# A change to a kernel

A Trainium2 kernel in raw Bass. Each change is traced through the code before it is run; then its result is given, and at the end why.

## The inputs

From the reference program:

~~~python
D_MODEL = 1024
BATCH = 1
SEQ = 128
DEPTH = 1
DEC_BATCH = 1
DEC_SEQ = 1024
PAST_LEN = 128
GRID_W = 64
H_A = 8
DK_A = 128
DV_A = 128
D_QK = H_A * DK_A
D_VA = H_A * DV_A
CHUNK = 64
CONV_K = 4
CONV_PAD_L = 2
D_B = 1024
NB_B = 8
BW_B = D_B // NB_B
LRU_C = 8.0
EPS = 1e-6
OFF_QKV = 2 * D_QK + D_VA
OFF_ZA = OFF_QKV + D_VA
OFF_XB = OFF_ZA + D_B
OFF_ZB = OFF_XB + D_B
IN_COLS = OFF_ZB + 4 * H_A
kernel_name = 'hybrid_gdn_rglru_prefix_diffusion_step'
~~~

The reference program's inputs, by name, type and shape:

~~~text
x_prompt: float32 [1, 128, 1024]
x_sample: float32 [1, 1024, 1024]
state_a_fwd: float32 [1, 1, 8, 128, 128]
state_a_bwd: float32 [1, 1, 8, 128, 128]
state_b_fwd: float32 [1, 1, 1024]
state_b_bwd: float32 [1, 1, 1024]
c: float32 [1, 1024]
c_ctx: float32 [1024]
norm_w: float32 [1, 1024]
w_mod: float32 [1, 1024, 3072]
b_mod: float32 [1, 3072]
w_in: float32 [1, 1024, 6176]
conv_a_w: float32 [1, 4, 3072]
conv_a_b: float32 [1, 3072]
a_log_fwd: float32 [1, 8]
dt_bias_fwd: float32 [1, 8]
a_log_bwd: float32 [1, 8]
dt_bias_bwd: float32 [1, 8]
onorm_a_w: float32 [1, 128]
conv_b_w: float32 [1, 4, 1024]
conv_b_b: float32 [1, 1024]
lru_wa_fwd: float32 [1, 8, 128, 128]
lru_ba_fwd: float32 [1, 1024]
lru_wx_fwd: float32 [1, 8, 128, 128]
lru_bx_fwd: float32 [1, 1024]
lru_lambda_fwd: float32 [1, 1024]
lru_wa_bwd: float32 [1, 8, 128, 128]
lru_ba_bwd: float32 [1, 1024]
lru_wx_bwd: float32 [1, 8, 128, 128]
lru_bx_bwd: float32 [1, 1024]
lru_lambda_bwd: float32 [1, 1024]
w_proj_a: float32 [1, 1024, 1024]
w_proj_b: float32 [1, 1024, 1024]
w_gate: float32 [1, 1024, 2048]
b_gate: float32 [1, 2048]
w_out: float32 [1, 1024, 1024]
final_norm_w: float32 [1024]
~~~

## The kernel

This version passes the check below. Parts that the changes do not touch are left out, as marked.

~~~python
from contextlib import ExitStack
import concourse.bass as bass
import numpy as np
from concourse import mybir
F32 = mybir.dt.float32
F32R = mybir.dt.float32r
ALU = mybir.AluOpType
ACT = mybir.ActivationFunctionType
AX = mybir.AxisListType
P = 128
D = 1024
KT = D // P
H = 8
# ... lines 14 to 17 left out
NG = NT // TG
# ... lines 19 to 27 left out
CONV = RAW - GAP
# ... lines 29 to 35 left out
PB_GATE = PB + 88
# ... lines 37 to 52 left out
        sb = lambda name, shape, dt=F32: ctx.enter_context(nc.sbuf_tensor(name, shape, dt))
# ... lines 54 to 62 left out
    def column(self, kind, h, d, t):
        return self.gates[:, kind, d, h, t:t + 1]
class Shared:
# ... lines 66 to 71 stand in the diff
            pass
        self.dt = sb("d_dt", [P, NI, P])
        flat = self.dt[:, :, :].rearrange("p t c -> p (t c)")
# ... lines 75 to 77 left out
def bc(ap, n):
    return ap.unsqueeze(1).broadcast_to([P, n, P])
def cols(ap, n):
    return ap.unsqueeze(2).broadcast_to([P, n, P])
def v3(ap):
    return ap.rearrange("p (j c) -> p j c", c=P)
def split_product(pe, out, hi, lo, rhi, rlo, k, last, stop=True):
# ... lines 85 to 100 left out
def gate_weights_in(sp, A, W, i):
    for k, name in enumerate(("lru_wa_fwd", "lru_wx_fwd", "lru_wa_bwd", "lru_wx_bwd")):
        sp.dma_start(W.gw[:, k, :], A[name][0, i]).then_inc(W.sems["gw_in"], 16)
def front_stage(nc, R, A, oa, rows, decay_rows, gate_rows, W):
    with ExitStack() as ctx:
        sb = lambda name, shape, dt=F32: ctx.enter_context(nc.sbuf_tensor(name, shape, dt))
# ... lines 107 to 110 left out
        B = 32
        Q = P // B
# ... lines 113 to 115 left out
        k2 = sb("d_k", [P, 2, CONV])
        q2 = sb("d_q", [P, CONV])
        v2 = sb("d_v", [P, CONV])
        row2 = sb("d_row2", [P, RAW])
        cb_ = sb("d_cb", [P, CONV])
# ... lines 121 to 133 left out
        x = (flat_of(w1)[:, 0:D], flat_of(w1)[:, D:2 * D], flat_of(w2)[:, 0:D], flat_of(w2)[:, D:2 * D])
        xn = (flat_of(dt)[:, 0:D], flat_of(dt)[:, D:2 * D])
# ... lines 136 to 141 left out
        graw = qgf[:, 896:1184].rearrange("p (t n) -> p t n", t=NT)
        gam = qgf[:, 1184:1328].rearrange("p (d h t) -> p d h t", d=DIRS, h=H)
        gx = qgf[:, 1328:1472].rearrange("p (t d h) -> p t d h", t=NT, d=DIRS)
# ... lines 145 to 152 stand in the diff
        sct = sb("silu_c_tanh", [P, 2 * KT])
        craw = sb("c_cols", [P, 2, KT])
        gain = sb("gain", [P, 2, KT])
# ... lines 156 to 175 left out
        bank = [ctx.enter_context(nc.psum_tensor(f"db{i}", [P, 512], F32)) for i in range(8)]
# ... lines 177 to 183 left out
        NF = NG + 1
# ... lines 185 to 188 left out
        S = {n: sem("d_" + n) for n in (
            "w_in", "w_hi", "w_lo",  "proj_mm", "proj_out", "clear", "taps", "tap0", "silu", "sq_q", "ssq_mm", "ssq",
            "kt", "ssk", "kn", "ssk4", "nc", "root", "kk", "u", "bf", "bb", "bin", "uz", "x_set", "t1", "t2",
            "w1d", "w1p", "w2c", "w2p", "w_lod", "tz", "vt_mm", "vt", "kq_mm", "kqt", "mt", "mt_out", "it", "it_out", "eg_in0", "eg_in1",
            "qg", "gr_in", "dsel", "dexp", "st_in", "p1", "vnu", "p2", "vk", "vn", "p3", "st", "st0", "ov",
            "consts_in", "rows_in", "small_in", "rows_zero", "c_in", "c_t", "c_done", "sil_c_t", "silu_c", "ident_in", "wm0", "wm1",
# ... lines 195 to 198 left out
        S["oa_store"], S["st_store"] = W.sems["oa_store"], W.sems["st_store"]
# ... lines 200 to 222 left out
        PRE, PERW = 3, 4
        X1 = PRE + PERW * (H - 1) + 3
        STEPS = NT
        block_of = lambda h, c: PRE + PERW * h + (c if h < H - 1 or c < 2 else 2)
# ... lines 227 to 251 left out
        def mod_rows(i):
            return slice(i * B, i * B + 2)
        def mod_bank(half_):
# ... lines 255 to 260 stand in the diff
            def load(j):
                if j:
                    low_done(sp, j - 1)
                sp.dma_start(wst[:, :, :], w_in[:, :, column_of[j]:column_of[j] + P]).then_inc(S["w_in"], 16)
            def decay_in(h):
                for d in range(DIRS):
                    src = decay_rows[GR_NEGCUM * DIRS + d, h * NT:(h + 1) * NT, :].rearrange("t p -> (t p)").unsqueeze(0)
                    sp.dma_start(dt[:, d * NT:(d + 1) * NT, :].rearrange("p t c -> p (t c)"),
                                 src.broadcast_to([P, NT * P])).then_inc(S["gr_in"], 16)
            def state_in(h):
                if h:
                    sp.wait_ge(S["ov"], h * STEPS * DIRS)
                for d, name in enumerate(("state_a_fwd", "state_a_bwd")):
                    sp.dma_start(state[:, d, :], A[name][0, 0, h]).then_inc(S["st_in"], 16)
            def store_branch(h):
                sp.wait_ge(S["fin"], (h + 1) * NF)
# ... lines 277 to 292 left out
            for t in range(KT):
# ... lines 294 to 302 left out
                elif t == 4:
                    sp.dma_start(wg, A["w_in"][0, :, 6 * D:6 * D + 4 * H].rearrange("(k p) n -> p k n", p=P)
                                 ).then_inc(S["wg_in"], 16)
            load(1)
# ... lines 307 to 310 left out
            load(2)
            load(3)
            sp.wait_ge(S["dec_copy"], 1)
# ... lines 314 to 346 stand in the diff
                    load(block_of(h, 3))
                sp.wait_ge(S["t2"], h + 1)
                sp.wait_ge(S["t1"], h + 1)
                for d in (1, 0):
                    if d == 0:
                        sp.wait_ge(S["w2c"], (h + 1) * 4)
                        sp.wait_ge(S["w2p"], (h + 1) * 4)
                    src = decay_rows[GR_EXPCUM * DIRS + d, h * NT + 1:(h + 1) * NT, :].rearrange("t p -> (t p)")
                    sp.dma_start(qg[:, d, 1:NT, :].rearrange("p t c -> p (t c)"),
                                 src.unsqueeze(0).broadcast_to([P, LAT])).then_inc(S[f"eg_in{d}"], 16)
                if not last:
                    sp.wait_ge(S["kqt"], (h + 1) * NG * DIRS)
                    decay_in(h + 1)
# ... lines 360 to 366 stand in the diff
                    sp.dma_start(W.wst[:, 1], A["w_gate"][0].rearrange("(k p) n -> p k n", p=P)[:, :, 0:P]
                                 ).then_inc(W.sems["w_in0"], 16)
# ... lines 369 to 383 stand in the diff
            pool.wait_ge(S["clear"], 2)
            for t in range(NT):
                pool.wait_ge(S["x_sq"], t + 1)
                pool.tensor_scalar(ms[:, t:t + 1], ss[:, t:t + 1], 1.0 / D, EPS, ALU.mult, ALU.add).then_inc(S["x_ms"], 1)
# ... lines 388 to 405 left out
            def set_identity(h):
                if h:
                    pool.wait_ge(S["ov"], h * STEPS * DIRS)
# ... lines 409 to 427 left out
            for h in range(H):
                last = h == H - 1
# ... lines 430 to 437 left out
                low(block_of(h, 1))
                pool.wait_ge(S["bf"], (h + 1) * Q)
                pool.wait_ge(S["bb"], (h + 1) * Q)
                low_done(pool, block_of(h, 1))
                pool.wait_ge(S["ro"], h)
                for b in range(Q):
# ... lines 444 to 449 stand in the diff
                    pool.tensor_copy(dst[bs, ns, bs], src_[bs, :].rearrange("p (b n) -> p n b", n=B)[:, ns, :]
                                     ).then_inc(S[sem], 1)
                fwd, bwd = slice(0, NT), slice(NT, NI)
                block(w2, amat, "w2p", 2, fwd)
                block(w2, amat, "w2p", 3, fwd)
                pool.wait_ge(S["t1"], h + 1)
                block(w1, temp, "w1p", 3, bwd)
                block(w1, temp, "w1p", 3, fwd)
                block(w1, temp, "w1p", 2, fwd)
                block(w2, amat, "w2p", 2, bwd)
                block(w1, temp, "w1p", 1, fwd)
                block(w2, amat, "w2p", 3, bwd)
                block(w1, temp, "w1p", 0, fwd)
                if not last:
                    select_decays(h + 1)
                    pool.wait_ge(S["w1d"], (h + 1) * 2)
# ... lines 466 to 471 stand in the diff
        def front_scalar(act):
            def high(j):
                act.wait_ge(S["w_in"], 16 * j + 16)
                if j >= 2:
                    act.wait_ge(S["proj_mm"], (j - 1) * NG)
                act.activation(whi[:, j % 2], wst[:, :, :], ACT.Copy).then_inc(S["w_hi"], 1)
            def evac(j, g, dst):
                gi = j * NG + g
                act.wait_ge(S["proj_mm"], gi + 1)
                for at, lo, hi in spans(g):
                    ins = act.activation(dst[:, at:at + hi - lo], proj_bank(gi)[:, lo:hi], ACT.Copy)
                ins.then_inc(S["proj_out"], 1)
            def evac_lru(j, g, q):
                gi = j * NG + g
                act.wait_ge(S["proj_mm"], gi + 1)
                evacuate_lru(act, rows, bank[6 + gi % 2], q).then_inc(S["proj_out"], 1)
            def next_key(h, g):
                if g == 0:
                    act.wait_ge(S["taps"], order(h, 1) + 1)
# ... lines 491 to 494 left out
            def next_value(h, g):
                if g == 0:
                    act.wait_ge(S["taps"], 3 * h + 3)
# ... lines 498 to 501 left out
            def next_query(h, g):
                if h == H - 1:
                    return
                if g == 0:
                    act.wait_ge(S["fin"], h * NF)
                evac(block_of(h, 2), g, row_of(h, 2))
            def z_out(h, g):
                if g == 0:
                    if h < H - 1:
                        act.wait_ge(S["taps"], 3 * h + 4)
                    else:
                        act.wait_ge(S["fin"], h * NF)
                evac(block_of(h, 3), g, row_of(h, 3))
            def first_tap(h, s):
                dst, c, src = (k2[:, h % 2, :], v2[:, :], q2[:, :])[s], QKV[s], row_of(h - 1, s)
                par = lambda a: R.par[:, PA_CONV + (a * 3 + c) * H + h:PA_CONV + (a * 3 + c) * H + h + 1]
                act.wait_ge(S["proj_out"], (block_of(h - 1, s) + 1) * NG)
                if s == 0 and h >= 2:
                    act.wait_ge(S["ov"], (h - 1) * STEPS * DIRS)
                elif s == 1:
                    act.wait_ge(S["vt_mm"], h * NG)
# ... lines 523 to 526 left out
            def silu(h, s):
                act.wait_ge(S["taps"], order(h, s) + 1)
                dst = (k2[:, h % 2, :], v2[:, :], q2[:, :])[s]
                act.activation(dst, dst, ACT.Silu).then_inc(S["silu"], 1)
            def silu_value(h, half):
                cs = (slice(0, HALF_ROW), slice(HALF_ROW, CONV))[half]
                act.wait_ge(S["taps"], order(h, 1) + 1)
# ... lines 534 to 536 left out
            def square_q(h):
                act.wait_ge(S["silu"], order(h, 2) + 1)
                act.activation(cb_[:, :], q2[:, :], ACT.Square).then_inc(S["sq_q"], 1)
# ... lines 540 to 634 left out
            for h in range(H):
                last = h == H - 1
# ... lines 637 to 659 left out
                if h:
                    act.wait_ge(S["w1d"], h * 2)
                    act.wait_ge(S["w1p"], h * 5)
                for b in range(Q):
                    bs = slice(b * B, (b + 1) * B)
                    act.activation(temp[bs, :].rearrange("p (b n) -> p n b", n=B)[:, NT:NI, :], umat[bs, NT:NI, bs],
                                   ACT.Copy).then_inc(S["bb"], 1)
                if h:
                    branch_scale(h - 1)
                def values(g):
                    act.wait_ge(S["vt_mm"], h * NG + g + 1)
# ... lines 671 to 684 left out
                if not last:
                    first_tap(h + 1, 0)
                    high(block_of(h, 2))
                for g in range(NG):
                    next_value(h, g)
                if not last:
                    first_tap(h + 1, 1)
# ... lines 692 to 697 stand in the diff
                    act.activation(w2[bs, ns, bs], amat[bs, :].rearrange("p (b n) -> p n b", n=B)[:, ns, :], ACT.Copy
                                   ).then_inc(S["w2c"], 1)
                first_block(0, slice(0, NT))
                first_block(1, slice(0, NT))
                act.wait_ge(S["t1"], h + 1)
                act.activation(w1[2 * B:3 * B, NT:NI, 2 * B:3 * B],
# ... lines 704 to 709 stand in the diff
                                   ).then_inc(S["mt_out"], 1)
                first_block(1, slice(NT, NI))
                next_query(h, 2)
                def back_out(level):
                    width = level * B
                    for p, (t0, t1) in reversed(tuple(enumerate(back_parts(level)))):
                        for d in range(DIRS if level < 3 else 1):
                            row0, at = back_row(level, d), back_at(level, d, p)
# ... lines 718 to 720 left out
                            act.activation((w1, w2)[d][row0:row0 + B, d * NT + t0:d * NT + t1, col:col + width],
                                           back_bank(level, d, p)[at:at + B, 0:(t1 - t0) * width].rearrange(
# ... lines 723 to 729 stand in the diff
                        t = step_tile(s, d)
                        if s < STEPS - 1:
                            act.wait_ge(S["vk"], (h * (STEPS - 1) + s) * DIRS + d + 1)
                        else:
                            act.wait_ge(S["p2"], (h * STEPS + s) * DIRS + d + 1)
                        if s or h:
                            act.wait_ge(S["ov"], (h * STEPS + s - 1) * DIRS + d + 1)
                        act.activation(vn[:, d, :], bank[3 + 2 * d][:, 0:P], ACT.Copy, scale=ncol[:, d, t:t + 1]
                                       ).then_inc(S["vn"], 1)
                    if s == 0:
                        for d in range(DIRS):
                            act.wait_ge(S["p3"], h * (STEPS - 1) * DIRS + d + 1)
                            if h:
                                act.wait_ge(S["st_store"], h * 16 * DIRS)
# ... lines 744 to 751 stand in the diff
                        elif s == 1:
                            silu(h + 1, 0)
                        elif s == 7:
                            silu_value(h + 1, 0)
                        elif s == 8:
# ... lines 757 to 766 stand in the diff
            act.wait_ge(S["xtaps"], 1)
            for g in range(2):
                evac_lru(X1, g, g)
        def front_tensor(pe):
            ident = R.ident[:, 0:P]
            ones = R.ident[:, P:P + 1]
            def project(j, g, ks=range(KT)):
                gi = j * NG + g
                if ks[0] == 0:
                    if g == 0:
                        low_done(pe, j)
                    if gi > 2 * NG:
                        pe.wait_ge(S["proj_out"], gi - 1)
                ts = slice(g * GW, (g + 1) * GW)
                for k in ks:
                    mm = split_product(pe, proj_bank(gi)[:, 0:GW], whi[:, j % 2, k, :], wlo[:, j % 2, k, :],
                                       R.hhi[:, k, ts], R.hlo[:, k, ts], k, k == KT - 1)
                if ks[-1] == KT - 1:
                    mm.then_inc(S["proj_mm"], 1)
# ... lines 786 to 876 left out
            pe.wait_ge(S["proj_out"], NG + 1)
# ... lines 878 to 885 left out
            for h in range(H):
                last = h == H - 1
# ... lines 888 to 909 left out
                turned(bank[4], value, 0).then_inc(S["vt_mm"], 1)
# ... lines 911 to 913 left out
                turned(bank[5], value, 1).then_inc(S["vt_mm"], 1)
                pe.wait_ge(S["u"], h * 2 * NG + 4)
                turned(bank[2], value, 2).then_inc(S["vt_mm"], 1)
# ... lines 917 to 930 left out
                for t in range(NT):
                    for b in range(Q):
                        mm = pe.matmul(bank[2][b * B:(b + 1) * B, 3 * P + t:3 * P + t + 1],
                                       cb_[:, tile_at(t) + b * B:tile_at(t) + (b + 1) * B], ones, start=True, stop=True)
                mm.then_inc(S["ssq_mm"], 1)
                project(block_of(h, 1), 2)
                if not last:
# ... lines 938 to 957 stand in the diff
                pe.wait_ge(S["w2c"], h * 4 + 2)
                pe.wait_ge(S["w2p"], h * 4 + 2)
                pe.wait_ge(S["w1d"], (h + 1) * 2)
                pe.wait_ge(S["w1c"], h + 1)
                pe.wait_ge(S["w1p"], h * 5 + 1)
                for g in range(NG):
                    for t in range(TG * g, TG * (g + 1)):
                        for b in range(Q):
                            bs = slice(b * B, (b + 1) * B)
# ... lines 967 to 973 left out
                def back(level):
                    width = level * B
                    parts = back_parts(level)
                    for i in range(max(t1 - t0 for t0, t1 in parts)):
                        for p, (t0, t1) in enumerate(parts):
                            if t0 + i >= t1:
                                continue
                            for d in range(DIRS):
                                t, row0, at = t0 + i, back_row(level, d), back_at(level, d, p)
                                col = (4 - level) * B if d == 0 else 0
                                ks = slice(0, P) if level == 3 else (slice(P // 2, P), slice(0, P // 2))[d]
                                mm = pe.matmul(back_bank(level, d, p)[at:at + B, i * width:(i + 1) * width],
                                               umat[ks, t, row0:row0 + B], vinv(d, t)[ks, col:col + width],
# ... lines 987 to 994 stand in the diff
                pe.wait_ge(S["w1p"], h * 5 + 2)
                pe.wait_ge(S["w2c"], h * 4 + 3)
                back(1)
                fill(2)
# ... lines 999 to 1001 left out
                pe.wait_ge(S["w1p"], h * 5 + 3)
# ... lines 1003 to 1006 left out
                pe.wait_ge(S["w1p"], h * 5 + 4)
                pe.wait_ge(S["w2p"], h * 4 + 3)
                back(3)
                fill(4)
                def outputs(s):
                    for d in range(DIRS):
                        t = step_tile(s, d)
                        pe.wait_ge(S["vn"], (h * STEPS + s) * DIRS + d + 1)
                        at = bank[0][:, 0:P] if t == 0 else bank[(t - 1) // 4][:, (t - 1) % 4 * P:((t - 1) % 4 + 1) * P]
# ... lines 1016 to 1020 left out
                pe.wait_ge(S["w1p"], (h + 1) * 5)
                pe.wait_ge(S["w2p"], (h + 1) * 4)
                for s in range(STEPS):
                    if s:
# ... lines 1025 to 1027 left out
                        for d in range(DIRS):
                            t = step_tile(s, d)
                            if s > 1:
                                pe.wait_ge(S["st"], (h * (STEPS - 2) + s - 2) * DIRS + d + 1)
# ... lines 1032 to 1038 stand in the diff
                            pe.wait_ge(S["vnu"], (h * (STEPS - 1) + s - 1) * DIRS + d + 1)
                            pe.wait_ge(S["vn"], (h * STEPS + s - 1) * DIRS + d + 1)
                        elif d == 0:
                            pe.wait_ge(S["vt"], (h + 1) * NG)
# ... lines 1043 to 1049 stand in the diff
                            pe.wait_ge(S["o0"], h + 1)
                        for d in range(DIRS):
                            t = step_tile(s, d)
                            pe.matmul(bank[(t - 1) // 4][:, (t - 1) % 4 * P:((t - 1) % 4 + 1) * P], qg[:, d, t, :],
                                      state[:, d, :], start=(s == 1), stop=False, skip_group_check=True)
                    if s < STEPS - 1:
                        for d in range(DIRS):
                            t = step_tile(s, d)
                            pe.wait_ge(S["vk"], (h * (STEPS - 1) + s) * DIRS + d + 1)
# ... lines 1059 to 1066 stand in the diff
            n_own = [0]
            def link(ins):
                n_own[0] += 1
                ins.then_inc(S["own"], 1)
                dve.wait_ge(S["own"], n_own[0])
            def conv(h, s, taps):
                dst, c, src = (k2[:, h % 2, :], v2[:, :], q2[:, :])[s], QKV[s], row_of(h - 1, s)
                par = lambda a: R.par[:, PA_CONV + (a * 3 + c) * H + h:PA_CONV + (a * 3 + c) * H + h + 1]
                j = order(0, s) if h == 0 else block_of(h - 1, s)
                for a in taps:
                    if a == 1 and h:
                        dve.wait_ge(S["tap0"], 3 * (h - 1) + s + 1)
                    if a == 0:
                        dve.wait_ge(S["proj_out"], (j + 1) * NG)
# ... lines 1081 to 1086 left out
                    else:
                        ins.then_inc(S["taps"], 1)
            def value_tap(h, a, half):
# ... lines 1090 to 1099 left out
                elif half:
                    ins.then_inc(S["taps"], 1)
            def lru_tap(a):
                par = lambda at: R.par[:, PB_LRU + at * H:PB_LRU + at * H + 1]
                if a == 0:
                    dve.wait_ge(S["proj_out"], (block_of(H - 1, 0) + 1) * NG)
# ... lines 1106 to 1117 left out
            def branch_out(h, g):
                dve.wait_ge(S["z2"], h + 1)
                dve.wait_ge(S["ot"], h * NG + g + 1)
                for at, lo, hi in spans(g):
                    dve.scalar_tensor_tensor(out=cc[:, g * GW + lo:g * GW + hi], in0=bank[(3, 0, 1)[g]][:, lo:hi],
                                             scalar=R.par[:, PB_ONORM:PB_ONORM + 1], in1=row_of(h, 3)[:, at:at + hi - lo],
                                             op0=ALU.mult, op1=ALU.mult).then_inc(S["fin"], 1)
# ... lines 1125 to 1240 left out
            for h in range(H):
                last = h == H - 1
# ... lines 1243 to 1270 left out
                if h:
                    dve.wait_ge(S["w1p"], h * 5)
# ... lines 1273 to 1278 left out
                dve.wait_ge(S["bf"], (h + 1) * Q)
                dve.wait_ge(S["bb"], (h + 1) * Q)
                dve.wait_ge(S["tz"], h + 1)
                if h:
                    dve.wait_ge(S["ov"], h * STEPS * DIRS)
# ... lines 1284 to 1305 left out
                for b in range(2):
                    bs = slice(b * B, (b + 1) * B)
# ... lines 1308 to 1311 left out
                for g in range(NG):
                    dve.wait_ge(S["kq_mm"], h * NG + g + 1)
                    for d in range(DIRS):
                        ts = slice(d * NT + TG * g, d * NT + TG * (g + 1))
# ... lines 1316 to 1328 stand in the diff
                    for a in range(TAPS):
                        lru_tap(a)
# ... lines 1331 to 1336 left out
                for p, (t0, t1) in reversed(tuple(enumerate(back_parts(3)))):
                    row0, at, width = back_row(3, 1), back_at(3, 1, p), 3 * B
# ... lines 1339 to 1343 left out
                for s in range(STEPS):
                    if s:
                        for d in range(DIRS):
                            t = step_tile(s, d)
                            dve.wait_ge(S["p1"], (h * (STEPS - 1) + s - 1) * DIRS + d + 1)
# ... lines 1349 to 1351 left out
                    if s < STEPS - 1:
                        for d in range(DIRS):
                            t = step_tile(s, d)
                            dve.wait_ge(S["p2"], (h * STEPS + s) * DIRS + d + 1)
                            if s:
                                dve.wait_ge(S["p3"], (h * (STEPS - 1) + s - 1) * DIRS + d + 1)
                            dve.tensor_scalar(vk[:, d, :], bank[3 + 2 * d][:, 0:P], nrest[:, d, t:t + 1], None, ALU.mult
                                              ).then_inc(S["vk"], 1)
                        if s:
                            for d in range(DIRS):
                                t = step_tile(s, d)
                                dve.wait_ge(S["p3"], (h * (STEPS - 1) + s) * DIRS + d + 1)
# ... lines 1364 to 1375 left out
        return S, X1 * NG + 2, sems, (front_sync, front_gpsimd, front_scalar, front_tensor, front_vector)
def tail_stage(nc, R, A, oa, ob, gb, gate_rows, rows, W, F, x1_out):
    with ExitStack() as ctx:
        sb = lambda name, shape, dt=F32: ctx.enter_context(nc.sbuf_tensor(name, shape, dt))
# ... lines 1380 to 1412 left out
        bank = [ctx.enter_context(nc.psum_tensor(f"mb{i}", [P, 512], F32)) for i in range(8)]
# ... lines 1414 to 1420 left out
        HALF = D // 2
# ... lines 1422 to 1425 left out
        S = {n: sem("t_" + n) for n in (
            "mm", "xz_out", "gate", "gate_t", "fold", "nb", "scaled", "gb_out0", "gb_out1", "o_in0", "o_in1", "o_in2",
            "x_in0", "x_in1", "store0", "store1", "x1_mm", "gate_mm", "o_mm", "own", "fin")}
# ... lines 1429 to 1500 left out
        def tail_sync(sp):
            def load(j):
                if j >= 2:
                    sp.wait_ge(S["w_lo"], was["w_lo"] + j - 1)
                sp.dma_start(wst[:, slot(j), :, :], source(stream[j])).then_inc(S[f"w_in{j % 2}"], 16)
# ... lines 1506 to 1581 left out
            for t in range(NT + 1):
# ... lines 1583 to 1589 left out
                if t == NT:
                    last = A["y_sample"][0, (NT - 2) * P:(NT - 1) * P, :]
# ... lines 1592 to 1602 left out
        def tail_gpsimd(pool):
# ... lines 1604 to 1610 left out
            for t in range(NT):
# ... lines 1612 to 1616 left out
                pool.tensor_scalar(ms[:, c], ss[:, c], 1.0 / D, EPS, ALU.mult, ALU.add).then_inc(S["ms"], 1)
                pool.wait_ge(S["ms"], was["ms"] + t + 1)
                if t >= 2:
                    pool.wait_ge(S["fin"], t - 1)
                pool.tensor_tensor(rs[:, c], ms[:, c], mhalf[:, :], ALU.pow).then_inc(S["rs"], 1)
        def tail_scalar(act):
            def high(item):
                j = place[item]
                act.wait_ge(S[f"w_in{j % 2}"], 16 * (j // 2 + 1))
                if item == 1:
                    act.wait_ge(S["x1_mm"], 1)
                elif 2 <= item < NB:
                    act.wait_ge(S["mm"], (item - 1) * NG)
                elif item == NB:
                    act.wait_ge(S["store"], was["store"] + 16 * H)
                    act.wait_ge(S["gb_out0"], 16 * KT // 2)
                    act.wait_ge(S["gb_out1"], 16 * KT // 2)
                elif item >= NB + KT - 2:
                    act.wait_ge(S["mm"], (item - KT + 1) * NG)
                act.activation(whi_of(item), wst[:, slot(j)], ACT.Copy).then_inc(S["w_hi"], 1)
            def evac(p, g):
                kind, i = blocks[p]
                act.wait_ge(S["mm"], p * NG + g + 1)
                if kind == "x":
                    if g == 0:
                        act.wait_ge(S["taps"], was["taps"] + i - 1)
# ... lines 1643 to 1647 left out
                elif kind == "g":
# ... lines 1649 to 1652 left out
                    at = PB_GATE + br * KT + m
                    act.activation(dst, bank_of(p, g)[:, 0:GW], ACT.Tanh, scale=0.5,
                                   bias=R.par[:, at:at + 1]).then_inc(S["gate"], 1)
# ... lines 1656 to 1660 left out
            def branch_high(n):
# ... lines 1662 to 1666 left out
                act.activation(R.hhi[:, n % KT, :], ost[n % NO], ACT.Copy).then_inc(S["o_hi"], 1)
            def row_high(i):
                if i:
                    act.wait_ge(S["taps"], was["taps"] + i)
                else:
                    act.wait_ge(S["st_store"], 16 * DIRS * H)
                act.activation(xch, xc, ACT.Copy).then_inc(S["xc_hi"], 1)
            def gate_high(i):
                if i:
                    act.wait_ge(S["taps"], was["taps"] + i)
                else:
                    act.wait_ge(F["ot"], H * NG)
                act.wait_ge(S["gw_in"], i * 64 + 64)
                act.activation(gwh[:, :, :], gw[:, :, :], ACT.Copy).then_inc(S["gw_hi"], 1)
# ... lines 1681 to 1687 stand in the diff
            z_tanh(0)
            high(1)
            for i in range(H):
# ... lines 1691 to 1693 left out
                for n in range(NGATE):
                    kind, g = n % 4, n // 4
                    act.wait_ge(S["gate_mm"], i * NGATE + n + 1)
                    at, width = groups[g]
# ... lines 1698 to 1736 left out
            for p in range(FIRST_A, NB):
# ... lines 1738 to 1743 left out
                if p == NB - 1:
                    for k in range(KT - 1):
                        act.wait_ge(S["tile"], was["tile"] + 2 * (KT - 1) + k + 1)
                        act.wait_ge(S["mix"], was["mix"] + (k + 1) * NG)
                        act.activation(R.hhi[:, k, :], mixed[:, k, :], ACT.Copy).then_inc(S["mix_hi"], 1)
# ... lines 1749 to 1752 left out
            act.activation(R.hhi[:, KT - 1, :], mixed[:, KT - 1, :], ACT.Copy).then_inc(S["mix_hi"], 1)
# ... lines 1754 to 1764 left out
            for n in range(2):
                ns = slice(n * HALF, (n + 1) * HALF)
# ... lines 1767 to 1772 left out
        def tail_tensor(pe):
# ... lines 1774 to 1780 left out
            def project(p):
                pe.wait_ge(S["w_lo"], was["w_lo"] + place[p] + 1)
                groups = [(g, (k,)) for k in range(KT) for g in range(NG)] if p in by_channel else [
                    (g, range(KT)) for g in range(NG)]
                for g, ks in groups:
                    if ks[0] == 0:
                        free(bank_of(p, g))
                    if g == 0 and p in (FIRST_A, FIRST_B):
                        pe.wait_ge(S["o_lo"], was["o_lo"] + (p == FIRST_B) * KT + ks[0] + 1)
                    for k in ks:
                        mm = product(p, g, k)
                    if ks[-1] == KT - 1:
                        mm.then_inc(S["mm"], 1)
                        used[bank_of(p, g).name] = (out_sem(p), out_count(p, g))
                    elif p in (FIRST_A - 1, FIRST_B - 1, NB - 1) and g == NG - 1:
                        mm.then_inc(S["tile"], 1)
# ... lines 1797 to 1802 left out
            for i in range(H):
                pe.wait_ge(S["xc_lo"], was["xc_lo"] + i + 1)
                pe.wait_ge(S["gw_lo"], was["gw_lo"] + i + 1)
                for n in range(NGATE):
                    kind, g = n % 4, n // 4
                    at, width = groups[g]
# ... lines 1809 to 1824 left out
            def output(idx, k):
                t, n = divmod(idx, 2)
                ts, ns = slice(t * P, (t + 1) * P), slice(n * HALF, (n + 1) * HALF)
# ... lines 1828 to 1842 left out
        def tail_vector(dve):
# ... lines 1844 to 1962 left out
            for t in range(NT - 1):
                if t >= 2:
                    dve.wait_ge(S[f"store{t % 2}"], 16 * (t // 2))
                for n in range(2):
                    ns = slice(n * HALF, (n + 1) * HALF)
# ... lines 1968 to 1979 left out
            for n in range(2):
                ns = slice(n * HALF, (n + 1) * HALF)
# ... lines 1982 to 1985 left out
                dve.tensor_tensor(y[:, t % 2, ns], y[:, t % 2, ns], x[:, t % 2, ns], ALU.add).then_inc(S["y_end"], 1)
            dve.wait_ge(S["rs"], was["rs"] + NT)
            for n in range(2):
                ns = slice(n * HALF, (n + 1) * HALF)
                dve.scalar_tensor_tensor(out=y[:, t % 2, ns], in0=y[:, t % 2, ns], scalar=rs[:, t % 2:t % 2 + 1],
                                         in1=fw[:, ns], op0=ALU.mult, op1=ALU.mult).then_inc(S["fin_end"], 1)
        return sems, (tail_sync, tail_gpsimd, tail_scalar, tail_tensor, tail_vector)
def build(nc, A):
    oa = nc.dram_tensor("branch_a", (D, TOK), F32, kind="Internal").ap()
    ob = nc.dram_tensor("branch_b", (D, TOK), F32, kind="Internal").ap()
    gb = nc.dram_tensor("merge_gates_b", (D, TOK), F32, kind="Internal").ap()
    decay_rows = nc.dram_tensor("decay_rows", (2 * DIRS, HT, P), F32, kind="Internal").ap()
    gate_rows = nc.dram_tensor("gate_rows", (2, D), F32, kind="Internal").ap()
    with ExitStack() as ctx:
        R = Resident(nc, ctx)
        rows = ctx.enter_context(nc.sbuf_tensor("padded_rows", [P, 2, RAW], F32))
        W = Shared(nc, ctx)
        F, x1_out, front_sems, front = front_stage(nc, R, A, oa, rows, decay_rows, gate_rows, W)
        tail_sems, tail = tail_stage(nc, R, A, oa, ob, gb, gate_rows, rows, W, F, x1_out)
# ... lines 2005 to 2027 left out
_INS = ["x_prompt", "x_sample", "state_a_fwd", "state_a_bwd", "state_b_fwd", "state_b_bwd", "c", "c_ctx", "norm_w",
        "w_mod", "b_mod", "w_in", "conv_a_w", "conv_a_b", "a_log_fwd", "dt_bias_fwd", "a_log_bwd", "dt_bias_bwd",
# ... lines 2030 to 2032 left out
_OUTS = [("y_prompt", (1, CTX, D)), ("y_sample", (1, LAT, D)), ("new_af", (1, 1, H, P, P)), ("new_ab", (1, 1, H, P, P)),
         ("new_bf", (1, 1, D)), ("new_bb", (1, 1, D))]
# ... lines 2035 to 2041 stand in the diff
        arrays[f"in_{name}"] = a
        args[name] = nc.dram_tensor(f"in_{name}", a.shape, mybir.dt.from_np(a.dtype), kind="ExternalInput").ap()
# ... lines 2044 to 2050 left out
~~~

## The check

Each version is built for the chip and then run in the instruction-level simulator with its race detector on. The run must end, and the outputs must be finite and agree with the reference within bounds. A version can fail by a data race, a semaphore race, a deadlock, NaN or inf, wrong values, a read of memory that it has not written, or a refusal by the build. The simulator fills memory that was never written with NaN and refuses most reads of bytes that still belong to an earlier tile.

## Change 1, to the kernel above

~~~diff
--- before.py
+++ after.py
@@ -66,6 +66,9 @@
     def __init__(self, nc, ctx):
         sb = lambda name, shape, dt=F32: ctx.enter_context(nc.sbuf_tensor(name, shape, dt))
         self.wst = sb("w", [P, 2, KT, P])
+        self.third = sb("w_mod_third", [P, 3, D])
+        self.third_b = sb("b_mod_third", [P, D // 4])
+        self.third_row = sb("mod_third", [P, D // 4])
         self.whi = sb("w_hi", [P, 2, KT, P], F32R)
         self.wlo = sb("w_lo", [P, 2, KT, P], F32R)
         with nc.sbuf_tensor("o_w_hi4", [P, D], F32R) as self.hi4, nc.sbuf_tensor("o_w_lo4", [P, D], F32R) as self.lo4:
@@ -145,8 +148,9 @@
         gu, gw, gl, gr, gt = (qgf[:, 1472 + 144 * i:1616 + 144 * i] for i in range(5))
         temp = W.wst[:, 1].rearrange("p k n -> p (k n)")
         wmod = (flat_of(kn)[:, 0:D], flat_of(vt)[:, 0:D], temp[:, 0:D], cb_[:, 0:D])
-        wlast = (k2[:, 0, 0:D], v2[:, 0:D], cb_[:, 0:D])
-        NL = len(wlast)
+        wlast = (*(W.third[:, n, :] for n in range(3)), k2[:, 0, 0:D], v2[:, 0:D], cb_[:, 0:D],
+                 W.third[:, 0, :], W.third[:, 1, :])
+        NL = 3
         modrow = k2[0:2, :, :].rearrange("p a c -> p (a c)")
         crow = v2[0:2 * KT, 0:P]
         sc = sb("silu_c", [P, 2, KT])
@@ -255,6 +259,8 @@
             return bank[(5, 1)[half_]]
         def gate_parts(t):
             return bank[0][:, t * 8 * H:(t + 1) * 8 * H] if t < NT - 1 else bank[5][:, 0:8 * H]
+        def gl_rows(n):
+            return slice(n * B, n * B + 2)
         def mt_bank(n):
             return bank[(0, 1, 3)[n % NG]]
         def front_sync(sp):
@@ -314,33 +320,41 @@
             sp.dma_start(decay_rows.rearrange("a r p -> r a p"), dec_rows).then_inc(S["dec_out"], 16)
             sp.wait_ge(S["dec_out"], 16)
             decay_in(0)
-            def gate_rows_in(ks):
-                for k in ks:
-                    if k == 0:
-                        sp.wait_ge(S["taps"], 3 * H)
-                    elif k == 1:
-                        sp.wait_ge(S["vt_mm"], H * NG)
-                    elif k == 2:
-                        sp.wait_ge(S["ssq_mm"], H)
-                    else:
-                        sp.wait_ge(S["gl_mm"], k - NL + 1)
-                    sp.dma_start(wlast[k % NL], A["w_mod"][0, k * P:(k + 1) * P, 2 * D:3 * D]
-                                 ).then_inc(S[f"gl_in{k % NL}"], 16)
+            def third_in(k):
+                if k == 3:
+                    sp.wait_ge(S["taps"], 3 * H)
+                elif k == 4:
+                    sp.wait_ge(S["vt_mm"], H * NG)
+                elif k == 5:
+                    sp.wait_ge(S["ssq_mm"], H)
+                elif k > 5:
+                    sp.wait_ge(S["gl_mm"], k - 5)
+                    sp.wait_ge(S[f"gl_in{k % NL}"], 32)
+                sp.dma_start(wlast[k], A["w_mod"][0, k * P:(k + 1) * P, 2 * D:3 * D]).then_inc(S[f"gl_in{k % NL}"], 16)
+            def third_bias_in():
+                for i in range(Q):
+                    at = 2 * D + i * D // 4
+                    sp.dma_start(W.third_b[gl_rows(i), :], A["b_mod"][0:1, at:at + D // 4].broadcast_to([2, D // 4])
+                                 ).then_inc(S["gl_bias"], 16)
             for h in range(H):
                 last = h == H - 1
                 state_in(h)
                 load(block_of(h, 1))
                 if not last:
                     load(block_of(h, 2))
+                if h == H - 2:
+                    for k in range(3):
+                        third_in(k)
+                    third_bias_in()
                 if last:
-                    gate_rows_in((0, 1))
+                    third_in(3)
+                    third_in(4)
                     load(block_of(h, 3))
-                    gate_rows_in((2,))
+                    third_in(5)
                     store_branch(h - 1)
-                    gate_rows_in(range(3, KT))
-                    sp.wait_ge(S["gl_mm"], 6)
-                    sp.dma_start(wlast[2][0:2, :], A["b_mod"][0:1, 2 * D:3 * D].broadcast_to([2, D])
-                                 ).then_inc(S["gl_bias"], 16)
+                    third_in(6)
+                    third_in(7)
+                    load(X1)
                 else:
                     if h:
                         store_branch(h - 1)
@@ -360,7 +374,6 @@
                 if not last:
                     load(block_of(h + 1, 0))
                 else:
-                    load(X1)
                     sp.wait_ge(S["w1d"], H * 2)
                     sp.wait_ge(S["w1p"], H * 5)
                     sp.wait_ge(S["w1c"], H)
@@ -369,15 +382,18 @@
                     sp.wait_ge(S["kqt"], H * NG * DIRS)
                     gate_weights_in(sp, A, W, 0)
                     sp.wait_ge(S["gl_row"], 2)
-                    sp.dma_start(gate_rows, wlast[0][0:2, :]).then_inc(S["gl_out"], 16)
+                    for i in range(Q):
+                        sp.dma_start(gate_rows[:, i * D // 4:(i + 1) * D // 4], W.third_row[gl_rows(i), :]
+                                     ).then_inc(S["gl_out"], 16)
                 sp.wait_ge(S["st0"], (h + 1) * DIRS)
                 for d, name in enumerate(("new_af", "new_ab")):
                     sp.dma_start(A[name][0, 0, h], state0[:, d, :]).then_inc(S["st_store"], 16)
             low_done(sp, X1)
             sp.dma_start(W.wst[:, 0], w_in[:, :, 5 * D + P:5 * D + 2 * P]).then_inc(W.sems["w_in1"], 16)
             store_branch(H - 1)
-            sp.wait_ge(S["gl_out"], 16)
+            sp.wait_ge(S["gl_out"], 16 * Q)
         def front_gpsimd(pool):
+            pool.memset(W.third_b[:, :], 0.0)
             pool.memset(rows_in_, 0.0).then_inc(S["rows_zero"], 1)
             pool.memset(half[:, 0, :], -0.5).then_inc(S["clear"], 1)
             pool.memset(half[:, 1, :], 0.5).then_inc(S["clear"], 1)
@@ -444,6 +460,11 @@
                     bs = slice(b * B, (b + 1) * B)
                     pool.memset(umat[bs, :, bs], 0.0).then_inc(S["uz"], 1)
                 pool.wait_ge(S["uz"], (h + 1) * Q)
+                if last:
+                    pool.wait_ge(S["gl_bias"], 16 * Q)
+                    pool.wait_ge(S["gl_row"], 1)
+                    pool.tensor_tensor(W.third_row[:, :], W.third_row[:, :], W.third_b[:, :], ALU.add).then_inc(S["gl_row"], 1)
+                    pool.wait_ge(S["gl_row"], 2)
                 pool.wait_ge(S["t2"], h + 1)
                 def block(dst, src_, sem, b, ns):
                     bs = slice(b * B, (b + 1) * B)
@@ -466,6 +487,8 @@
                     clear_tail(h + 1)
                     low(block_of(h + 1, 0))
                 else:
+                    pool.wait_ge(S["w1p"], H * 5)
+                    pool.wait_ge(S["w2p"], H * 4)
                     low(X1)
             pool.wait_ge(S["osum"], H)
             pool.tensor_tensor(ro[:, :], osum[:, :], half[:, 0, :], ALU.pow).then_inc(S["ro"], 1)
@@ -692,6 +715,10 @@
                 high(block_of(h, 3))
                 next_query(h, 0)
                 next_query(h, 1)
+                if last:
+                    act.wait_ge(S["gl_mm"], KT)
+                    act.activation(W.third_row[:, :], bank[3][:, 0:D // 4], ACT.Copy).then_inc(S["gl_row"], 1)
+                    z_out(h, 0)
                 act.wait_ge(S["t2"], h + 1)
                 def first_block(b, ns):
                     bs = slice(b * B, (b + 1) * B)
@@ -704,6 +731,8 @@
                                temp[2 * B:3 * B, :].rearrange("p (b n) -> p n b", n=B)[:, NT:NI, :], ACT.Copy
                                ).then_inc(S["w1c"], 1)
                 first_block(0, slice(NT, NI))
+                if last:
+                    high(X1)
                 for g in range(NG):
                     act.wait_ge(S["mt"], h * NG + g + 1)
                     act.activation(umat[:, TG * g:TG * (g + 1), :], v3(mt_bank(g)[:, 0:GW]), ACT.Copy
@@ -723,7 +752,7 @@
                                                "p (t c) -> p t c", c=width), ACT.Copy).then_inc(S["it_out"], 1)
                 back_out(1)
                 back_out(2)
-                z_out(h, 0)
+                z_out(h, 1 if last else 0)
                 back_out(3)
                 for s in range(STEPS):
                     for d in range(DIRS):
@@ -744,8 +773,8 @@
                             act.activation(state0[:, d, :], bank[2 + 2 * d][:, P:2 * P], ACT.Copy).then_inc(S["st0"], 1)
                         act.wait_ge(S["ov"], (h * STEPS + 1) * DIRS)
                         act.activation(kacc[:, 0, :], bank[0][:, 0:P], ACT.Copy).then_inc(S["o0"], 1)
-                    if s == (0 if last else 4):
-                        high(X1 if last else block_of(h + 1, 0))
+                    if s == 4 and not last:
+                        high(block_of(h + 1, 0))
                     if not last:
                         if s == 0:
                             first_tap(h + 1, 2)
@@ -757,10 +786,8 @@
                             silu_value(h + 1, 1)
                         for n in range(*((0, 0), (0, 0), (0, 2), (2, 7), (7, 8), (8, 14), (14, NI), (0, 0), (0, 0))[s]):
                             decays(h + 1, n)
-                    if s == STEPS // 2:
-                        z_out(h, 1)
-                    elif last and s == STEPS - 1:
-                        z_out(h, 2)
+                    if s == (1 if last else STEPS // 2):
+                        z_out(h, 2 if last else 1)
             branch_sums(H - 1)
             z_silu(H - 1)
             branch_scale(H - 1)
@@ -938,20 +965,39 @@
                     for g in range(NG):
                         project(block_of(h, 2), g)
                 else:
-                    pe.wait_ge(S["proj_out"], block_of(h, 3) * NG)
-                    for k in range(KT):
+                    pe.wait_ge(S["fin"], h * NF)
+                    def third(k):
                         pe.wait_ge(S[f"gl_in{k % NL}"], 16 * (k // NL + 1))
-                        for n in range(2):
-                            mm = pe.matmul(bank[6 + n][0:2, :], sc[:, :, k], wlast[k % NL][:, n * 512:(n + 1) * 512],
+                        for i in range(Q):
+                            mm = pe.matmul(bank[3][gl_rows(i), 0:D // 4], sc[:, :, k], wlast[k][:, i * D // 4:(i + 1) * D // 4],
                                            start=(k == 0), stop=(k == KT - 1))
                         mm.then_inc(S["gl_mm"], 1)
+                    for k in range(6):
+                        third(k)
                 units = [(g, k) for g in range(NG) for k in range(KT)]
-                shares = (0, 8, 2, 2, 1, 1, 1, 1, 2, 1, 1, 2, 1, 1) if last else (2, 2, 2, 3, 1, 3, 2, 2, 2, 1, 1, 1, 1, 1)
+                lru_units = [(g, k) for g in range(2) for k in range(KT)]
+                shares = (16, 2, 2, 2, 2) if last else (4, 2, 2, 3, 2, 2, 2, 1, 1, 1, 1, 1, 1, 1)
+                lru_shares = (2, 2, 2, 2, 2, 2, 2, 1, 1)
                 def fill(n):
                     first = sum(shares[:n])
                     for g, k in units[first:first + shares[n]]:
                         project(block_of(h, 3), g, (k,))
-                fill(0)
+                def scan_fill(s):
+                    if not last:
+                        return fill(5 + s)
+                    first = sum(lru_shares[:s])
+                    for g, k in lru_units[first:first + lru_shares[s]]:
+                        project(X1, g, (k,))
+                if last:
+                    for g, k in units[0:6]:
+                        project(block_of(h, 3), g, (k,))
+                    third(6)
+                    third(7)
+                    for g, k in units[6:16]:
+                        project(block_of(h, 3), g, (k,))
+                    pe.wait_ge(S["gl_row"], 1)
+                else:
+                    fill(0)
                 pe.wait_ge(S["uz"], (h + 1) * Q)
                 if h:
                     pe.wait_ge(S["fin"], h * NF)
@@ -987,8 +1033,6 @@
                                                start=True, stop=True)
                                 if t == t1 - 1:
                                     mm.then_inc(S["it"], 1)
-                if last:
-                    pe.wait_ge(S["gl_row"], 2)
                 fill(1)
                 pe.wait_ge(S["mt_out"], (h + 1) * NG)
                 pe.wait_ge(S["kqt"], h * NG * DIRS + 2 * DIRS)
@@ -1032,7 +1076,7 @@
                             pe.matmul(bank[2 + 2 * d][:, 0:P], key(t), state[:, d, :], start=True, stop=True
                                       ).then_inc(S["p1"], 1)
                     if s:
-                        fill(5 + s)
+                        scan_fill(s)
                     for d in range(DIRS):
                         t = step_tile(s, d)
                         if s:
@@ -1043,7 +1087,7 @@
                         pe.matmul(bank[3 + 2 * d][:, 0:P], vinv(d, t), vnu[:, d, :] if s else vt[:, t, :],
                                   start=True, stop=True).then_inc(S["p2"], 1)
                     if s == 0:
-                        fill(5 + s)
+                        scan_fill(s)
                     else:
                         if s == 1:
                             pe.wait_ge(S["qg"], (h + 1) * DIRS)
@@ -1059,8 +1103,6 @@
                             pe.matmul(bank[2 + 2 * d][:, P:2 * P], kn[:, t, :], vk[:, d, :], start=True, stop=True
                                       ).then_inc(S["p3"], 1)
                     outputs(s)
-            for g in range(2):
-                project(X1, g)
             for g, b in enumerate((3, 0, 1)):
                 branch_turned(H - 1, g, bank[b])
         def front_vector(dve):
@@ -1316,13 +1358,6 @@
                         dve.tensor_tensor(kq[:, ts, :], v3(bank[(4, 5, 2)[g]][:, 0:GW]), dt[:, ts, :], ALU.mult
                                           ).then_inc(S["kqt"], 1)
                 query_norms(h)
-                if last:
-                    dve.wait_ge(S["gl_mm"], KT)
-                    dve.wait_ge(S["gl_bias"], 16)
-                    for n in range(2):
-                        ns = slice(n * 512, (n + 1) * 512)
-                        dve.tensor_tensor(wlast[0][0:2, ns], bank[6 + n][0:2, :], wlast[2][0:2, ns], ALU.add
-                                          ).then_inc(S["gl_row"], 1)
                 if not last:
                     conv(h + 1, 0, range(1, TAPS))
                 else:
@@ -1681,7 +1716,7 @@
             row_high(0)
             gate_high(0)
             act.wait_ge(F["fin"], H * (NG + 1))
-            act.wait_ge(F["gl_out"], 16)
+            act.wait_ge(F["gl_out"], 64)
             high(0)
             act.wait_ge(S["x1_mm"], 1)
             evacuate_lru(act, rows, bank[7], 2).then_inc(S["xz_out"], 1)
@@ -2035,7 +2070,7 @@
 def kernel(**inputs):
     import concourse.bacc as _bacc
     from concourse.bass_utils import run_bass_kernel_spmd as _run
-    nc = _bacc.Bacc("TRN2", target_bir_lowering=False, num_devices=1)
+    nc = _bacc.Bacc("TRN2", target_bir_lowering=False, num_devices=1, dynamic_dma_scratch_size=2048)
     arrays, args = {}, {}
     for name in _INS:
         a = np.ascontiguousarray(inputs[name])
~~~

### Trace

1. The hunks in order.
   - `Shared`: `third` [P,3,1024], `third_b` and `third_row` [P,256] each, all fp32.
   - `wlast` grows to eight entries: `third` 0–2, `k2[:, 0]`, `v2`, `cb_`, then `third` 0 and 1 again. `NL = 3` now only numbers the `gl_in` semaphores.
   - `gl_rows(n)`: partitions 32n to 32n+1.
   - SP: `third_in`, `third_bias_in`; slabs 0–2 and the bias at h=6, the rest at h=7; `load(X1)` earlier; four `gl_out` stores.
   - Pool: memset of `third_b`; bias add on `third_row`; two waits before `low(X1)`.
   - ACT: copy of `bank[3]` to `third_row`; `z_out` and `high(X1)` earlier.
   - PE: `third(k)` into `bank[3]`, new shares, `X1` projected during the scan.
   - DVE: bias add removed, with its waits on `gl_mm` and `gl_bias`.
   - Tail `gl_out` count 64; DMA scratch set to 2048.

2. Space. The growth is 3·1024·4 + 256·4 + 256·4 = 12288 + 1024 + 1024 = 14336 bytes per partition. The Trainium skill's SBUF page gives 16 KiB of DMA-descriptor scratch; 16384 − 2048 = 14336. The sum balances to the byte, assuming the parameter sets that scratch. No added DMA is issued from Pool.

3. Shapes. Each product is K=128, M=2, N=256 into rows 32i of `bank[3]`, which is 1 KiB inside one 2 KiB bank. The columns i·256 to i·256+256 cover 1024 for i=0..3. The four open groups sit in four quadrants. The Trainium skill's PSUM page makes start clear bits per bank and quadrant, so the group at quadrant 1 does not clear quadrant 0. Legal.

4. Does ACT's 128-partition copy of `bank[3][:, 0:256]` read unwritten PSUM? Only eight rows come from `third`. `branch_turned` and the `mt` groups of earlier heads used this bank over the full height: `v3(mt_bank(2)[:, 0:GW])` was itself read over all partitions. The remaining rows hold old finite data and are never stored.

5. Is `bank[3]` free for the group? PE waits `S["fin"] >= h * NF`, so head 6's `branch_out` has read it. The seventh head's projections use banks 6 and 7. Before the `mt` products reuse bank 3, PE waits `gl_row >= 1`, which ACT's copy posts. Closed.

6. `gl_row`: ACT posts 1 after `gl_mm >= 8`; Pool waits 1, adds and posts 2; SP waits 2. Pool's increment cannot precede ACT's, so neither wait is ambiguous. The `third_b` memset carries no increment, but the next Pool memset posts `rows_zero`. By the GPSIMD page each core finishes its share of one instruction before the next, so full completion of the second implies the first. Whether SP waits on `rows_zero` is in left-out lines.

7. `gl_bias` receives four times 16 and the only wait is 64. `gl_out` likewise receives 64 and is waited at 64. Totals are safe whatever the completion order.

8. Counts of the fills. Last head: 16+2+2+2+2 = 24 units, with 6 + 10 = 16 before `fill(1)`. Other heads: 4+2+2+3+2+2+2+7 = 24. The LRU shares give 7·2+1+1 = 16 for two groups. `scan_fill(0)` starts X1 group 0, which needs `proj_out >= X1*NG - 1`, meaning z groups 0 and 1 evacuated; both come before ACT's scan. Group 1 starts at s=4 (first share sum 8) and needs z group 2, which ACT evacuates at s=1. No cycle.

9. Does `third(6)` deadlock? SP's `third_in(6)` needs `gl_mm >= 1`, `gl_in0 >= 32` and head 6's `fin`. PE runs `third(0)` through `third(5)` first, and those slabs are gated on `taps` 24, `vt_mm` 24 and `ssq_mm` 8, all reached before. The location of block 3's low half for the last head is left out.

10. Now the slab semaphores. `third_in(k)` posts 16 on `gl_in{k % 3}`. On `gl_in0` the order is k=0 (h=6), k=3 (h=7), k=6 (h=7). PE waits 16 for k=0, 32 for k=3, 48 for k=6.
   For k=6, SP waits `gl_mm >= 1` and `gl_in0 >= 32`, so both predecessors have landed. Closed for 6, and in the same way for 7 on `gl_in1`.

11. For k=3, what orders slab 0's increments before slab 3's? The only gate is `sp.wait_ge(S["taps"], 3 * H)`. `taps` counts convolution steps, which do not consume slab 0. The removed code gated its fourth slab with `gl_mm >= 1`, so slab 0 had been waited on and multiplied before slab 3 was issued. The new code has no such gate.

12. Is there an indirect order? Slab 0's arrival is visible only through `gl_in0`. Its first printed reader is PE's `pe.wait_ge(S["gl_in0"], 16)` in `third(0)`, in head 7; SP's wait at 32 comes after slab 3 is issued. SP's waits between the two issues are on `w_in` consumption, `t1`, `t2`, `w2c`, `w2p`, `kqt`, `st0`, `ov` and `fin`; none carries slab 0's completion. Left-out parts of `store_branch` cannot obviously do so either.

13. Does sharing the SP queue order them? The Trainium skill's DMA page says completion is not FIFO per issuing engine, and warns that two DMAs in flight on one semaphore can meet the earlier wait with the later one's engine completions. So the wait at 16 may be filled partly by slab 3, letting PE read `W.third[:, 0, :]` before it has landed. The elapsed time of most of a head makes that unlikely in practice, but it is not an order.

14. The same holds for k=4 on `gl_in1`, gated by `vt_mm >= 24`, and for k=5 on `gl_in2`, gated by `ssq_mm >= 8`. PE posts both of those before `third(0)`, so neither implies that slab 1 or 2 was waited for. Three pairs are exposed.

15. Removed DVE waits: formerly `gl_mm >= KT` stood before `lru_tap`. If the taps write `v2` or `cb_`, a data race on slabs 4 or 5 would follow. The destination is left out, so this stays open. `load(X1)` writes `wst` only after `low_done` of the previous block, which closes it.

16. Weighing. Space, bank reuse, counts and the scan fill close. The firmest fault on printed lines is `gl_in0/1/2` shared by two unordered DMAs with a wait at the intermediate 16. It exists in the order graph on every schedule, and it is met at the last head. The forecast is a semaphore race; a pass remains possible if the checker treats one queue's completions as ordered.

Verdict before the run: it fails with a semaphore race (chance of passing: 27 in 100).

### Result

The version passed the check. It also gave the right result on a Trainium2 chip.

## Why change 1 passed

A near version failed with a data race:

~~~text
RaceCondition: Serialization hazard (Pool instruction with Q7 core 0 reading SBUF partitions 32-47 then Pool instruction with Q7 core 2 reading SBUF partitions 32-47): the earlier instruction is Pool instruction #223 and engine Pool is only synchronized with Pool instructions through #216 when the current instruction issues; two Q7 cores both reading, or both writing, the same 16 SBUF partitions at the same time can corrupt data and hang the Pool engine (seen on trn2 hardware). Make the Pool engine wait for the earlier instruction's completion before it issues the current one.
Earlier instruction:
[cut]
~~~

From that version to this one:

~~~diff
--- before.py
+++ after.py
@@ -488,4 +488,6 @@
                     low(block_of(h + 1, 0))
                 else:
+                    pool.wait_ge(S["w1p"], H * 5)
+                    pool.wait_ge(S["w2p"], H * 4)
                     low(X1)
             pool.wait_ge(S["osum"], H)
~~~

The deciding rule comes from the message: two Q7 cores must not both read, or both write, the same 16 SBUF partitions at once, so Pool must wait for the earlier instruction before issuing the later one. Cores count from an operand's start partition.

For the last head, `block(w1, temp, "w1p", 1, fwd)` reads `temp` from partition 32, so core 0 reads 32-47. `low(X1)` splits full-height weights, where core 2 has 32-47. Without the two waits, the near version fails on exactly this core pair. The message does not name the source lines. Likely #223 is that block, the seventh of nine, with Pool synchronised through #216, just before the first.

The added `pool.wait_ge(S["w1p"], H * 5)` and `pool.wait_ge(S["w2p"], H * 4)` need every block: five `w1p` and four `w2p` per head. All nine are therefore complete before `low(X1)`.

The earlier kernel likely got this order indirectly. Its `high(X1)` ran at scan step 0, after ACT's `vk` wait, and that chain passes through PE's `w1p` and `w2p` waits. Moving `high(X1)` ahead of the `mt` evacuation removed that order. The simulator and the chip run both passed.

The trace in hindsight. Step 12 went wrong: "none carries slab 0's completion". SP issues slab 0 in head 6, then `load(block_of(h + 1, 0))`, which is load 31. Before slab 3 it issues load 32, which calls `low_done(sp, j - 1)`, and load 31's split follows the full `w_in` count. The Trainium skill's DMA page makes each engine's semaphore increment land after every earlier write from that engine. Both transfers appear to span 128 partitions and so all 16 engines, so load 31's full count likely implies slab 0's data and increments have landed. Step 13 cited only the in-flight warning and missed this; the same chain covers slabs 1 and 2. Step 11's "The only gate" overlooks that `low_done`, and step 14's "Three pairs are exposed" and step 16's forecast fall with it; the race detector reported no such fault in the passing version.

Step 1 listed "two waits before `low(X1)`" but no later step examined them. Comparing `block`'s start partition 32 with the full-height `low(X1)`, and the moved `high(X1)`, would have shown the real risk. The pass means that the race detector found no race of the kind step 15 asks about, though the lines that decide it are left out.

To carry over. When a change issues a full-height Pool instruction earlier, check that Pool has waited for preceding Pool instructions whose operands start at another partition. Before calling two DMAs on one semaphore unordered, look for a later 16-engine DMA of the same queue whose full count was awaited in between.
